# A change to a kernel

A Trainium2 kernel in raw Bass. Each change is traced through the code before it is run; then its result is given, and at the end why.

## The inputs

From the reference program:

~~~python
D_MODEL = 1024
BATCH = 1
SEQ = 512
DEPTH = 1
CHUNK = 64
Q_BLOCK = 128
SB_HEADS = 8
SB_HD = 64
SB_DIM = SB_HEADS * SB_HD
ML_HEADS = 4
ML_HD = 128
ML_DIM = ML_HEADS * ML_HD
CONV_W = 4
MEM_LEN = 256
MEM_HEADS = 4
MEM_HD = 128
MEM_DIM = MEM_HEADS * MEM_HD
N_BRANCH = 3
N_KEYS = 128
N_EXPERTS = N_KEYS * N_KEYS
PEER_HEADS = 8
PEER_QDIM = 256
PEER_HALF = PEER_QDIM // 2
PEER_TOPK = 16
PEER_BLOCK = 128
EPS = 1e-6
IN_COLS = 3 * SB_DIM + 3 * ML_DIM + 2 * ML_HEADS + ML_DIM + MEM_DIM + N_BRANCH * D_MODEL
kernel_name = "hybrid_stickbreak_mlstm_memxattn_peer"
_drawn_inputs = setup_inputs
def setup_inputs(seed: int = 0) -> dict:
    key = jax.random.key(seed)
    ks = jax.random.split(key, 26)
    def nrm(k, shape, scale):
        return jax.random.normal(k, shape, jnp.float32) * scale
    L = DEPTH
    return {
        "x": nrm(ks[0], (BATCH, SEQ, D_MODEL), 1.0),
        "mem": nrm(ks[1], (BATCH, MEM_LEN, D_MODEL), 1.0),
        "g_mix": 1.0 + nrm(ks[2], (L, D_MODEL), 0.1),
        "w_in": nrm(ks[3], (L, D_MODEL, IN_COLS), D_MODEL ** -0.5),
        "b_igate": nrm(ks[4], (L, ML_HEADS), 0.1),
        "b_fgate": 3.0 + nrm(ks[5], (L, ML_HEADS), 0.5),
        "conv_w": nrm(ks[6], (L, CONV_W, 2 * ML_DIM), 0.5),
        "conv_b": nrm(ks[7], (L, 2 * ML_DIM), 0.02),
        "ml_norm_g": 1.0 + nrm(ks[8], (L, ML_HD), 0.1),
        "mem_norm_g": 1.0 + nrm(ks[9], (L, D_MODEL), 0.1),
        "w_mem_kv": nrm(ks[10], (L, D_MODEL, 2 * MEM_DIM), D_MODEL ** -0.5),
        "q_norm_g": 1.0 + nrm(ks[11], (L, MEM_HD), 0.1),
        "k_norm_g": 1.0 + nrm(ks[12], (L, MEM_HD), 0.1),
        "w_sb_o": nrm(ks[13], (L, SB_DIM, D_MODEL), SB_DIM ** -0.5),
        "w_ml_o": nrm(ks[14], (L, ML_DIM, D_MODEL), ML_DIM ** -0.5),
        "w_mem_o": nrm(ks[15], (L, MEM_DIM, D_MODEL), MEM_DIM ** -0.5),
        "b_gate": nrm(ks[16], (L, N_BRANCH * D_MODEL), 0.1),
        "w_out": nrm(ks[17], (L, D_MODEL, D_MODEL), D_MODEL ** -0.5),
        "g_ffn": 1.0 + nrm(ks[18], (L, D_MODEL), 0.1),
        "w_peer_q": nrm(ks[19], (L, D_MODEL, PEER_HEADS * PEER_QDIM), D_MODEL ** -0.5),
        "peer_k1": nrm(ks[20], (L, PEER_HEADS, N_KEYS, PEER_HALF), PEER_HALF ** -0.5),
        "peer_k2": nrm(ks[21], (L, PEER_HEADS, N_KEYS, PEER_HALF), PEER_HALF ** -0.5),
        "peer_u": nrm(ks[22], (L, N_EXPERTS, D_MODEL), D_MODEL ** -0.5),
        "peer_v": nrm(ks[23], (L, N_EXPERTS, D_MODEL), 0.5),
    }
def setup_inputs(seed=0):
    import zlib
    import numpy as np
    out = dict(_drawn_inputs(seed))
    spreads = {}
    factors = {'b_igate': 64.0, 'conv_b': 3.348, 'q_norm_g': 3.16, 'k_norm_g': 3.259}
    for name, (base, spread) in spreads.items():
        noise = np.random.default_rng([zlib.crc32(name.encode()), seed]).standard_normal(out[name].shape)
        drawn = base * np.exp(spread * noise) if base else spread * noise
        out[name] = __import__('jax').numpy.asarray(drawn.astype(out[name].dtype))
    for name, factor in factors.items():
        out[name] = (out[name] * factor).astype(out[name].dtype)
    return out
~~~

## The kernel

This version passes the check below. Parts that the changes do not touch are left out, as marked.

~~~python
from contextlib import ExitStack
import concourse.bass as bass
import numpy as np
from concourse import mybir
F32 = mybir.dt.float32
F32R = mybir.dt.float32r
BF16 = mybir.dt.bfloat16
U32 = mybir.dt.uint32
ALU = mybir.AluOpType
ACT = mybir.ActivationFunctionType
AX = mybir.AxisListType
P = 128
T = 512
TT = T // P
D = 1024
KD = D // P
MEM = 256
MT = MEM // P
SBH, SBD = 8, 64
MLH = 4
NH = 4
HD = 128
BANK = 512
CAUSAL_AT = [0, 512, 1024, 896]
CAUSAL = 1280
EPS = 1e-6
HD_SCALE = HD ** -0.5
# ... lines 28 to 41 left out
PAIRS = SBH // 2
MASKED = -1.0e30
EARLY = (N_GATE + 8, N_GATE + 12, N_GATE + 16)
SPREAD = 128.0
KEEP = 1.0 - 1.0 / SPREAD
I_T, I_IF, I_N, I_KV, I_G, I_BR, I_OUT, I_PQ = 4, 20, 21, 37, 41, 65, 77, 85
# ... lines 48 to 78 left out
C_MIX, C_MEM, C_FFN, C_BGATE, C_CONVW, C_CONVB, C_MLG, C_QG, C_KG, NCOLS = 0, 8, 16, 24, 48, 80, 88, 89, 90, 91
def at_least(eng, sem, value):
    if isinstance(value, int) and value <= 0:
        return
    eng.wait_ge(sem, value)
def build(nc, A, out, gates_dram, pre_dram, acts_dram):
    ctx = ExitStack()
    with ctx:
        def sb(name, cols, dt=F32, rows=P):
            return ctx.enter_context(nc.sbuf_tensor(name, [rows, cols], dt))
        def sem(name):
            return ctx.enter_context(nc.semaphore(name))
# ... lines 91 to 105 left out
        def carve(name, at, size, dt=F32):
            assert at + size <= STORE, (name, at + size)
            with ExitStack() as held:
                if at:
                    held.enter_context(nc.sbuf_tensor("before_" + name, [P, at], F32))
                place[name] = held.enter_context(nc.sbuf_tensor(name, [P, size], dt))
            return place[name][:, :]
        def carve_r(name, at, size):
            return carve(name, at, size, F32R)
        xs = carve("xs", 0, 4096)
        mems = carve("mems", 4096, 2048)
        xT_r = carve_r("xT_r", 6144, 8192)
        w_raw = carve("w_raw", 14336, 4096)
        w_r = carve_r("w_r", 18432, 4096)
        projT = carve("projT", 22528, 8192)
        projT_r = carve_r("projT_r", 22528, 8192)
        sb_v = carve("sb_v", 30720, 2048)
        ml_v = carve("ml_v", 32768, TT * MLH * (HD + 1))
        ml_o = carve("ml_o", 34832, 2048)
        mem_q = carve("mem_q", 36880, 2048)
        y_sbT = carve("y_sbT", 38928, 2048)
        y_mlT = carve("y_mlT", 22528, 2048)
        y_memT = carve("y_memT", 43024, 2048)
        rows = carve("rows", 40976, 4096)
        wf_raw = carve("wf_raw", 50192, KD * MLH)
        r_all = carve("r_all", 40976, 2048)
        work = carve("work", 45072, 5120)
        memT_r = carve_r("memT_r", 46096, 4096)
        tri_r = carve_r("tri_r", 50704, P)
        ones_r = carve_r("ones_r", 50832, P)
        mask = carve("mask", 50960, P)
        ident_bf = carve("ident_bf", 51088, P, BF16)
        mask_bf = carve("mask_bf", 51152, P, BF16)
        rest_r = carve_r("rest_r", 51216, P)
        rstd_b = carve("rstd_b", 51344, T)
        w_y = carve_r("w_y", 36880, 4096)
        rstd_p = carve("rstd_p", 31744, T)
        mem_qT = carve("mem_qT", 0, 2048)
        mem_kT = carve("mem_kT", 2048, 1024)
        mem_k = carve("mem_k", 3072, 1024)
        mem_v = carve("mem_v", 4096, 1024)
        qk_squares = carve("qk_squares", 0, 3072)
# ... lines 148 to 153 stand in the diff
        x_again = carve("x_again", 26624, 4096)
        y_r = carve_r("y_r", 30720, 12288)
        gate_s = carve("gate_s", 45072, 4096)
        merged_r = carve_r("merged_r", 30720, 8192)
        h_res = carve("h_res", 0, 4096)
        hT_r = carve_r("hT_r", 4096, 8192)
        h_scaled = carve("h_scaled", 22528, 4096)
        junk = carve("junk", 43008, 1024)
        g_row = carve("g_row", 44032, 1024)
        g_line = carve("g_line", 45072, 1024)
        w_x = carve_r("w_x", 46096, 4096)
        u_raw = [carve(f"uraw{s}", at, 1024) for s, at in enumerate((12288, 13312, 22528, 23552))]
# ... lines 166 to 204 left out
        x_scaled = projT[:, 0:4096].rearrange("p (n t) -> p n t", t=256)
        mem_scaled = projT[:, 0:2048].rearrange("p (k t) -> p k t", t=MEM)
        qryT3 = qryT.rearrange("p (g t) -> p g t", t=T)
# ... lines 208 to 213 stand in the diff
        mem_v3 = mem_v.rearrange("p (t c) -> p t c", c=512)
        mem_qT3 = mem_qT.rearrange("p (h t) -> p h t", t=T)
        mem_kT3 = mem_kT.rearrange("p (h t) -> p h t", t=MEM)
        y_ml4 = y_ml.rearrange("p (t h c) -> p t h c", t=TT, c=HD)
        y_ml3 = y_ml.rearrange("p (t c) -> p t c", c=512)
        yT = [y.rearrange("p (g t) -> p g t", t=T) for y in (y_sbT, y_mlT, y_memT)]
        gate_s3 = gate_s.rearrange("p (s c) -> p s c", c=2 * T)
        conv_out = work[:, 0:1024].rearrange("p (s t) -> p s t", t=T)
        lk = [work[:, 0:CAUSAL], work[:, CAUSAL:2 * CAUSAL]]
# ... lines 223 to 228 stand in the diff
            return rows[0:4, n * T:(n + 1) * T]
        r_abs, r_f, r_lf, r_b, r_a, r_max, r_m, r_zero = (row(n) for n in range(8))
        r_all3 = r_all.rearrange("p (h t) -> p h t", t=T)
        S_X, S_Q, S_K, S_ML, S_H = 0, 6, 22, 30, 46
# ... lines 233 to 264 left out
        ps = ctx.enter_context(nc.psum_tensor("ps", [P, 8 * BANK], F32))
# ... lines 266 to 284 left out
        const_set, const_made = sem("const_set"), sem("const_made")
# ... lines 286 to 291 left out
        squared, rooted = sem("squared"), sem("rooted")
# ... lines 293 to 301 left out
        proj_out, n_out, pq_out, h_out, out_tile = sem("proj_out"), sem("n_out"), sem("pq_out"), sem("h_out"), sem("out_tile")
        pre_out, sig_done, br_used, gated = sem("pre_out"), sem("sig_done"), sem("br_used"), sem("gated")
# ... lines 304 to 323 stand in the diff
            sem("mpT_out"), sem("my_done"), sem("my_out"))
        h_rooted, h_normed, hT_done, hT_hi, hT_out = (
# ... lines 326 to 355 left out
        def _(pool):
            pool.memset(ident[:, :], 0.0).then_inc(const_set, 1)
            pool.memset(neg_tri[:, :], -1.0).then_inc(const_set, 1)
            pool.memset(neg_ones[:, :], -1.0).then_inc(const_set, 1)
            pool.memset(eps_col[:, :], EPS).then_inc(const_set, 1)
            pool.memset(ml_v4[:, :, :, HD:HD + 1], 1.0).then_inc(const_set, 1)
            pool.memset(mask, 0.0).then_inc(const_set, 1)
            pool.wait_ge(const_set, CONSTS)
            pool.affine_select(out=ident[:, :], in_=ident[:, :], compare_op=ALU.not_equal, fill=1.0, base=0,
                               pattern=[[-1, P]], channel_multiplier=1).then_inc(const_made, 1)
            pool.affine_select(out=neg_tri[:, :], in_=neg_tri[:, :], compare_op=ALU.is_ge, fill=0.0, base=0,
                               pattern=[[-1, P]], channel_multiplier=1).then_inc(const_made, 1)
            pool.affine_select(out=mask, in_=mask, compare_op=ALU.is_gt, fill=MASKED, base=0,
                               pattern=[[1, P]], channel_multiplier=-1).then_inc(const_made, 1)
            pool.iota(iota_top[:, :], pattern=[[1, TOPK]], base=0, channel_multiplier=0,
# ... lines 371 to 377 left out
            def low_ws(base, count):
                def four(o, m):
                    for q in range(m):
# ... lines 381 to 383 left out
                        pool.tensor_tensor(wr4[:, n % 2, 1, :], raw3[:, n % 4, :], wr4[:, n % 2, 0, :].bitcast(F32),
                                           ALU.subtract).then_inc(w_lo_ready, 1)
# ... lines 386 to 390 left out
            def low_one(n):
                pool.tensor_tensor(slot_of(n)[:, 1, :], raw3[:, n % 4, :], slot_of(n)[:, 0, :].bitcast(F32),
                                   ALU.subtract).then_inc(w_lo_ready, 1)
# ... lines 394 to 399 left out
            for n in range(2, 6):
                pool.wait_ge(w_hi_ready, n)
                at_least(pool, item_done, n - 3)
                low_one(n)
            low_ws(6, I_IF - 5)
            low_ws(I_IF + 2, I_KV - 1 - I_IF)
# ... lines 406 to 414 stand in the diff
                pool.wait_ge(w_hi_ready, n)
                if n >= I_PQ + 2:
                    pool.wait_ge(item_done, n - 3)
                s_ = slot_of(n)
                pool.tensor_tensor(s_[:, 1, :], raw3[:, n % 4, :], s_[:, 0, :].bitcast(F32),
                                   ALU.subtract).then_inc(w_lo_ready, 1)
# ... lines 421 to 424 left out
            for n in range(N_TOP):
                pool.wait_ge(u_hi, n + 1)
                pool.tensor_tensor(u2[n % 4][:, 1, :], u_raw[n % 4], u2[n % 4][:, 0, :].bitcast(F32),
                                   ALU.subtract).then_inc(u_lo, 1)
        @block.sync
        def _(sp):
# ... lines 431 to 448 left out
            sp.dma_start(wf_raw.rearrange("p (k c) -> p k c", c=MLH),
                         A["w"][weights_of(I_IF) + 1].rearrange("p (k c) -> p k c", c=P)[:, :, 0:MLH]).then_inc(if_in, 16)
# ... lines 451 to 463 left out
            sp.wait_ge(rows_made, 1)
# ... lines 465 to 590 left out
        def _(pe):
# ... lines 592 to 726 left out
            def gate_item(m):
                at_least(pe, pre_out, m - (m == GATE_ASIDE))
# ... lines 729 to 731 left out
                n_item(V_AT[j], V_AT[j] % 2, j, 4, mr4, MT)
                gate_item(j)
# ... lines 734 to 740 stand in the diff
                        at = (i * TT + t) * 4
                        ins = turn(bank(6)[:, at:at + 4], r[:, t * P:(t + 1) * P], 4)
                ins.then_inc(cols_turned, 1)
            def causal(s, kt, q0=None):
                q0 = kt if q0 is None else q0
                at = s * 3 * BANK + CAUSAL_AT[kt] + (q0 - kt) * P
                return ps[:, at:at + T - q0 * P]
            def part(buf, kt, q0=None, q1=TT):
                q0 = kt if q0 is None else q0
                return buf[:, CAUSAL_AT[kt] + (q0 - kt) * P:CAUSAL_AT[kt] + (q1 - kt) * P]
# ... lines 751 to 774 left out
            def sb_values(p):
# ... lines 776 to 781 left out
                ins.then_inc(y_done, 1)
# ... lines 783 to 794 left out
            pe.wait_ge(cols_out, 1)
            sb_values(PAIRS - 1)
            gate_item(16)
            def ml_scores(h):
                at_least(pe, num_out, h - 1)
                pe.wait_ge(ml_split_lo, 2 * h + 2)
                for w, (key, query) in enumerate(((4 + h, h), (12 + h, 8 + h))):
                    for kt in range(TT):
                        ins = pe.matmul(causal(h % 2, kt), projR3[:, key, kt * P:(kt + 1) * P],
                                        projR3[:, query, kt * P:T], start=w == 0 and kt != 3, stop=w == 1,
# ... lines 805 to 816 stand in the diff
                ml_scores(h + 1)
                gate_item(17 + h)
# ... lines 819 to 821 left out
            pe.wait_ge(qk_normed, 2)
            pe.wait_ge(num_out, MLH)
# ... lines 824 to 834 left out
            def mem_scores(h):
                at_least(pe, mexp_ready, h - 1)
                for t in range(TT):
                    at = (h % 2) * 2 * BANK + t * MEM
# ... lines 839 to 844 left out
            def turn_ml():
                pe.wait_ge(ml_normed, 2)
                for h in range(MLH):
# ... lines 848 to 850 left out
                    ins.then_inc(mlT_done, 1)
# ... lines 852 to 871 left out
            def branch(b):
                pe.wait_ge(y_hi, b + 1)
                for i in range(4):
# ... lines 875 to 879 left out
                    for w in range(2):
# ... lines 881 to 886 left out
                        for e in range(2):
                            for k in range(4):
                                at = (w * 4 + k) * T
# ... lines 890 to 1022 left out
            def gate_group(g, s):
                pe.wait_ge(oh_ready, g + 1)
                at_least(pe, gate_out, g if s % 4 == 0 else g - 2)
                for q in range(GT):
                    for w in range(2):
                        at = (2 + 2 * (s % 4 % 3)) * BANK + q * P
# ... lines 1029 to 1070 left out
        def _(act):
# ... lines 1072 to 1087 left out
            def high_w(n, q, back=2):
# ... lines 1089 to 1092 left out
                act.activation(slot_of(n)[:, 0, :], raw3[:, q, :], ACT.Copy, scale=KEEP).then_inc(w_hi_ready, 1)
            def high_x(k, side):
                act.wait_ge(turned, side * KD + k // 2 * 2 + 2)
                act.activation(side_of(xr4[:, 0], k, side), x_part(k, side), ACT.Copy,
                               scale=cols[:, C_MIX + k:C_MIX + k + 1]).then_inc(xT_hi, 1)
# ... lines 1098 to 1101 left out
            act.activation(wr4[:, 1, 0, :], raw3[:, 1, :], ACT.Copy, scale=KEEP).then_inc(w_one_hi, 1)
# ... lines 1103 to 1108 left out
            act.wait_ge(squared, 1)
            act.activation(roots[:, 0:TT], sums[:, 0:TT], ACT.Sqrt, bias=eps_col[:, :],
                           scale=1.0 / D).then_inc(rooted, 1)
            high_w(3, 3, back=4)
            def mem_high(k):
                act.wait_ge(turned, 2 * KD + k + 2)
                for i in (k, k + 1):
                    act.activation(mr4[:, 0, i, :], mem_part(i), ACT.Copy,
                                   scale=cols[:, C_MEM + i:C_MEM + i + 1]).then_inc(memT_hi, 1)
                for i in (k, k + 1):
                    act.wait_ge(memT_hi, i + 1)
                    act.activation(mem_scaled[:, i, :], mr4[:, 0, i, :].bitcast(F32), ACT.Copy,
                                   scale=SPREAD - 1.0).then_inc(mem_far, 1)
# ... lines 1122 to 1128 left out
            act.activation(roots[:, TT:S_Q], sums[:, TT:S_Q], ACT.Sqrt, bias=eps_col[:, :],
                           scale=1.0 / D).then_inc(rooted, 1)
# ... lines 1131 to 1136 left out
            for n in range(7, I_IF + 3):
                if n == I_IF:
                    act.wait_ge(if_in, 32)
                    act.wait_ge(w_in[I_IF % 4], (I_IF // 4 + 1) * 16)
                    link(act.activation(raw3[:, I_IF % 4, :].rearrange("p (k c) -> p k c", c=P)[:, :, 32:32 + MLH],
                                        wf_raw.rearrange("p (k c) -> p k c", c=MLH), ACT.Copy))
                high_w(n, n % 4)
                if n in SILU_BEHIND:
                    silu(SILU_BEHIND[n])
            act.wait_ge(if_rows, 1)
# ... lines 1147 to 1153 stand in the diff
                    if n > I_N + 2:
                        high_w(n, n % 4)
                    if (b, j) in SILU_AFTER:
# ... lines 1157 to 1165 stand in the diff
                return ps[:, s * 3 * BANK:s * 3 * BANK + CAUSAL]
            def ln_pair(p):
                act.wait_ge(z_ready, p + 1)
                link(act.activation(lk[0], region(0), ACT.Abs))
                for h in range(2):
# ... lines 1171 to 1173 left out
                    act.activation(lk[h], lk[h], ACT.Ln, bias=1.0).then_inc(ln_ready, 1)
            def hi_part(h):
                act.wait_ge(keep_ready, h + 1)
                act.activation(lkr[0][h % 2], lk[h % 2], ACT.Copy).then_inc(keep_hi, 1)
            def exp_part(h):
                act.wait_ge(suffix_done, h + 1)
                at_least(act, y_done, h // 2)
                act.activation(aw[h % 2], region(h % 2), ACT.Exp).then_inc(a_ready, 1)
            def high_ws(*ns):
                for n in ns:
                    high_w(n, n % 4)
# ... lines 1185 to 1190 stand in the diff
                ln_pair(p)
                n = I_G + GATES_IN_KV + 3 * p + 2
                hi_part(2 * p)
                hi_part(2 * p + 1)
                high_ws(n, n + 1)
                exp_part(2 * p)
                exp_part(2 * p + 1)
# ... lines 1198 to 1221 stand in the diff
            act.activation(y_r[:, 0:2048], y_sbT, ACT.Copy, scale=1.0 / SPREAD).then_inc(y_hi, 1)
            high_ws(I_G + 23)
            def mem_exp(h):
                act.wait_ge(mmax_ready, h + 1)
                at_least(act, mpT_done, h - 1)
                for t in range(TT):
                    at = (h % 2) * 2 * BANK + t * MEM
                    d = 8 + (h % 2) * 4 + t
                    ins = act.activation(probs[h % 2][:, t * MEM:(t + 1) * MEM], ps[:, at:at + MEM], ACT.Exp,
                                         bias=den[:, (h % 2) * 4 + t:(h % 2) * 4 + t + 1], accum_out=den[:, d:d + 1])
# ... lines 1232 to 1235 left out
            for h in range(NH):
                act.wait_ge(mpT_done, h + 1)
                at_least(act, my_done, h - 1)
                act.activation(probsT[:, h % 2, :, :], bank(4, 2).rearrange("p (m t) -> p m t", t=T),
                               ACT.Copy).then_inc(mpT_out, 1)
                if h + 2 < NH:
                    mem_exp(h + 2)
                elif h == 2:
                    for q in range(MLH):
                        act.wait_ge(mlT_done, q + 1)
                        act.activation(yT[1][:, q, :], bank(q), ACT.Copy,
                                       scale=cols[:, C_MLG:C_MLG + 1]).then_inc(mlT_out, 1)
            high_ws(I_G + 25)
            act.wait_ge(mlT_out, MLH)
            act.activation(y_r[:, 4096:6144], y_mlT, ACT.Copy, scale=1.0 / SPREAD).then_inc(y_hi, 1)
# ... lines 1251 to 1253 left out
            act.activation(y_r[:, 8192:10240], y_memT, ACT.Copy, scale=1.0 / SPREAD).then_inc(y_hi, 1)
# ... lines 1255 to 1261 left out
            def merged_hi(q):
                act.wait_ge(br_used, 18 + 2 * q)
                act.activation(merged_r[:, q * D:(q + 1) * D], bank(2 * q, 2), ACT.Copy,
                               scale=1.0 / SPREAD).then_inc(m_hi, 1)
# ... lines 1266 to 1292 left out
            def root_h(t):
                c_ = slice(S_H + t, S_H + t + 1)
                link(square_h(1, t))
                act.activation(roots[:, c_], sums[:, c_], ACT.Sqrt, bias=sums[:, S_H + 8 + t:S_H + 9 + t],
                               scale=1.0 / (D * SPREAD * SPREAD)).then_inc(h_rooted, 1)
            def scale_h(t):
                act.wait_ge(h_factors, t + 2)
                for b in range(2):
                    half = slice(b * BANK, (b + 1) * BANK)
                    act.activation(hs3[:, t, half], hs3[:, t, half], ACT.Copy,
                                   scale=rstd[:, S_H + t:S_H + t + 1]).then_inc(h_scaled_act, 1)
# ... lines 1304 to 1395 left out
        def _(dve):
# ... lines 1397 to 1402 left out
            dve.tensor_tensor(rest_r, neg_ones[:, :], neg_tri[:, :], ALU.subtract).then_inc(sb_consts, 1)
            def low_w(n):
                dve.wait_ge(w_hi_ready, max(n, 1))
                at_least(dve, item_done, n - 1)
                dve.tensor_tensor(wr4[:, n % 2, 1, :], raw3[:, n % 4, :], wr4[:, n % 2, 0, :].bitcast(F32),
                                  ALU.subtract).then_inc(w_lo_dve, 1)
# ... lines 1409 to 1412 left out
            dve.scalar_tensor_tensor(out=sb_v[:, 0:D], in0=xs3[:, 0, :], scalar=1.0, in1=xs3[:, 0, :],
                                     op0=ALU.mult, op1=ALU.mult, accum_out=sums[:, 0:1]).then_inc(squared, 1)
            dve.wait_ge(w_in[0], 16)
            dve.tensor_scalar(wr4[:, 0, 0, :], raw3[:, 0, :], KEEP, None, ALU.mult).then_inc(w_hi_ready, 1)
            low_w(0)
            def x_low(k, side):
# ... lines 1419 to 1421 left out
                dve.scalar_tensor_tensor(out=side_of(xr4[:, 1], k, side), in0=x_part(k, side), scalar=key_cols[:, k:k + 1],
                                         in1=x_scaled[:, n, :], op0=ALU.mult, op1=ALU.subtract).then_inc(xT_out, 1)
            def mem_low(k):
                dve.wait_ge(mem_far, k + 1)
                dve.scalar_tensor_tensor(out=mr4[:, 1, k, :], in0=mem_part(k), scalar=key_cols[:, KD + k:KD + k + 1],
                                         in1=mem_scaled[:, k, :], op0=ALU.mult, op1=ALU.subtract).then_inc(memT_out, 1)
# ... lines 1428 to 1430 left out
            dve.tensor_tensor(wr4[:, 1, 1, :], raw3[:, 1, :], wr4[:, 1, 0, :].bitcast(F32), ALU.subtract).then_inc(w_lo_dve, 1)
            for k in range(KD):
                x_low(k, 1)
            dve.wait_ge(rooted, 1)
# ... lines 1435 to 1437 left out
            def take_keys():
                dve.wait_ge(rooted, 2)
# ... lines 1440 to 1443 left out
                                      ALU.mult).then_inc(k_out, 1)
            def square_keys():
# ... lines 1446 to 1452 stand in the diff
                dve.wait_ge(proj_out, g + 1)
                at_least(dve, silu_done, g - 1)
                x_, y_ = projT3[:, 8 + g, :], conv_out[:, g % 2, :]
                w = [cols[:, C_CONVW + g * 4 + k:C_CONVW + g * 4 + k + 1] for k in range(4)]
                link(dve.tensor_scalar(y_, x_, w[3], cols[:, C_CONVB + g:C_CONVB + g + 1], ALU.mult, ALU.add))
# ... lines 1458 to 1480 left out
                    conv(CONV_AFTER[j])
            low_w(I_IF + 1)
# ... lines 1483 to 1489 stand in the diff
            link(dve.tensor_tensor_scan(r_b, r_lf, r_zero, 0.0, ALU.add, ALU.add))
            link(dve.scalar_tensor_tensor(out=r_a, in0=r_max, scalar=bif[:, 0:1], in1=r_b,
                                          op0=ALU.add, op1=ALU.subtract))
            link(dve.tensor_tensor_scan(r_max, r_a, r_a, 0.0, ALU.max, ALU.max))
            dve.tensor_tensor(r_m, r_b, r_max, ALU.add).then_inc(rows_made, 1)
# ... lines 1495 to 1515 left out
            for m in range(3):
                take_gate(m)
                low_w(I_KV + 3 + 2 * m)
                if m == 0:
# ... lines 1520 to 1526 stand in the diff
                                  ALU.mult).then_inc(n_out, 1)
            take_gate(3)
# ... lines 1529 to 1535 stand in the diff
            def norm_k():
                k_ = mem_k.rearrange("p (g c) -> p g c", c=HD)
                dve.tensor_tensor(k_, k_, spread(rstd[:, S_K:S_ML], 8, HD), ALU.mult).then_inc(qk_normed, 1)
            def region(s):
                return ps[:, s * 3 * BANK:s * 3 * BANK + CAUSAL]
            def keep(h):
# ... lines 1542 to 1548 left out
                for k in (2, 1):
                    at = CAUSAL_AT[k] + P
# ... lines 1551 to 1555 left out
            def low_part(h):
                dve.wait_ge(keep_hi, h + 1)
                dve.tensor_tensor(lkr[1][h % 2], lk[h % 2], lkr[0][h % 2].bitcast(F32), ALU.subtract).then_inc(keep_lo, 1)
            def take_y(p):
                dve.wait_ge(y_done, p + 1)
                dve.tensor_scalar(yT[0][:, p, :], bank(6), SPREAD, None, ALU.mult).then_inc(y_out, 1)
            def decay(h):
                if h == 0:
                    dve.wait_ge(row_in, 32)
                    dve.wait_ge(cols_out, 1)
                dve.wait_ge(*((suffix_done, SBH - 1 + h) if h < 2 else (y_done, PAIRS)))
                for kt in range(TT):
                    ins = dve.tensor_scalar(ew[h][:, CAUSAL_AT[kt]:CAUSAL_AT[kt] + T - kt * P],
                                            r_all3[:, h, kt * P:T],
                                            key_cols[:, kt * 4 + h:kt * 4 + h + 1], 0.0, ALU.subtract, ALU.max)
                ins.then_inc(d_ready, 1)
            def split_low(h):
                dve.wait_ge(ml_split_hi, 2 * h + 1)
                dve.scalar_tensor_tensor(out=projR3[:, 8 + h, :], in0=projR3[:, h, :].bitcast(F32), scalar=1.0 - SPREAD,
                                         in1=projT3[:, 8 + h, :], op0=ALU.mult, op1=ALU.add).then_inc(ml_split_lo, 1)
                dve.wait_ge(ml_split_hi, 2 * h + 2)
                dve.tensor_tensor(projR3[:, 12 + h, :], projT3[:, 12 + h, :], projR3[:, 4 + h, :].bitcast(F32),
                                  ALU.subtract).then_inc(ml_split_lo, 1)
# ... lines 1579 to 1582 left out
            for p in range(PAIRS):
# ... lines 1584 to 1593 left out
                if p == PAIRS - 1:
                    dve.wait_ge(cols_turned, 1)
                    dve.tensor_copy(key_cols[:, :], bank(6)[:, 0:32]).then_inc(cols_out, 1)
# ... lines 1597 to 1602 left out
                elif p == 1:
                    norm_k()
# ... lines 1605 to 1636 stand in the diff
                    split_low(3)
                    take_gate(18)
            dve.wait_ge(num_out, MLH)
# ... lines 1640 to 1646 stand in the diff
            def scale_ml(half):
                y_ = y_ml[:, half * D:(half + 1) * D].rearrange("p (g c) -> p g c", c=HD)
                dve.tensor_tensor(y_, y_, spread(rstd[:, S_ML + half * 8:S_ML + half * 8 + 8], 8, HD),
                                  ALU.mult).then_inc(ml_normed, 1)
            gate_ml()
            take_gate(21)
            dve.wait_ge(ml_factors, 2)
# ... lines 1654 to 1666 left out
            def low_y(b):
                dve.wait_ge(y_hi, b + 1)
                dve.scalar_tensor_tensor(out=y_r[:, b * 4096 + 2048:(b + 1) * 4096],
                                         in0=y_r[:, b * 4096:b * 4096 + 2048].bitcast(F32), scalar=1.0 - SPREAD,
                                         in1=(y_sbT, y_mlT, y_memT)[b], op0=ALU.mult, op1=ALU.add).then_inc(y_lo, 1)
# ... lines 1672 to 1677 left out
            for h in range(NH):
# ... lines 1679 to 1685 left out
                dve.tensor_scalar(yT[2][:, h, :], bank(6), SPREAD, None, ALU.mult).then_inc(my_out, 1)
# ... lines 1687 to 1774 left out
            def top16(vals, idx, width, src, src2):
                n = len(vals)
                def at(x, g):
# ... lines 1778 to 1982 left out
~~~

## The check

Each version is built for the chip and then run in the instruction-level simulator with its race detector on. The run must end, and the outputs must be finite and agree with the reference within bounds. A version can fail by a data race, a semaphore race, a deadlock, NaN or inf, wrong values, a read of memory that it has not written, or a refusal by the build. The simulator fills memory that was never written with NaN and refuses most reads of bytes that still belong to an earlier tile.

## Change 1, to the kernel above

~~~diff
--- before.py
+++ after.py
@@ -148,6 +148,10 @@
         lk_hi = carve_r("lk_hi", 0, 2 * CAUSAL)
         lk_lo = carve_r("lk_lo", 45072, 2 * CAUSAL)
         pre_stage = carve("pre_stage", 5120, 1024)
+        aw_r = carve_r("aw_r", 45072 + 2 * CAUSAL, 2 * CAUSAL)
+        ml_v_wide = carve("ml_v_wide", 32768, TT * MLH * (HD + 1) + 1)
+        ml_v_low = carve_r("ml_v_low", 32768, TT * MLH * (HD + 1) + 1)
+        ml_v_high = [carve_r(f"ml_v_high{t}", at, MLH * (HD + 1) + 1) for t, at in enumerate((43024, 43552, 44080, 30720))]
         y_ml = carve("y_ml", 40976, 2048)
         squares = carve("squares", 24576, 2048)
         mergedT = carve("mergedT", 22528, 4096)
@@ -208,6 +212,7 @@
         keysT3 = keysT.rearrange("p (g k) -> p g k", k=NKEYS)
         sb_v3 = sb_v.rearrange("p (t c) -> p t c", c=512)
         ml_v4 = ml_v.rearrange("p (t h c) -> p t h c", t=TT, c=HD + 1)
+        ml_v_parts = (ml_v_high, [ml_v_low[:, t * MLH * (HD + 1):] for t in range(TT)])
         ml_o3 = ml_o.rearrange("p (t c) -> p t c", c=512)
         mem_q3 = mem_q.rearrange("p (t c) -> p t c", c=512)
         mem_k3 = mem_k.rearrange("p (t c) -> p t c", c=512)
@@ -223,6 +228,8 @@
         lkr = [(x[:, 0:CAUSAL], x[:, CAUSAL:2 * CAUSAL]) for x in (lk_hi, lk_lo)]
         aw = [work[:, 2 * CAUSAL:3 * CAUSAL], work[:, 3 * CAUSAL:4 * CAUSAL]]
         ew = lk + aw
+        ew_hi = [lkr[0][h % 2] for h in range(MLH)]
+        ew_lo = [lkr[1][0], lkr[1][1], aw_r[:, 0:CAUSAL], aw_r[:, CAUSAL:2 * CAUSAL]]
         probs = [work[:, 0:1024], work[:, 1024:2048]]
         probsT = work[:, 2048:4096].rearrange("p (s m t) -> p s m t", s=2, t=T)
         def row(n):
@@ -304,20 +311,20 @@
         pre_stored = [sem(f"pre_stored{s}") for s in range(2)]
         pre_back = [sem(f"pre_back{s}") for s in range(4)]
         y_hi, y_lo, m_hi, m_lo = sem("y_hi"), sem("y_lo"), sem("m_hi"), sem("m_lo")
-        if_ln = sem("if_ln")
-        rows_made, thr_made, cols_turned, cols_out = sem("rows_made"), sem("thr_made"), sem("cols_turned"), sem("cols_out")
+        rows_made, if_made, cols_turned, cols_out = sem("rows_made"), sem("if_made"), sem("cols_turned"), sem("cols_out")
         conv_done, silu_done, x_far = sem("conv_done"), sem("silu_done"), sem("x_far")
-        qk_squared, qk_rooted, qk_normed = sem("qk_squared"), sem("qk_rooted"), sem("qk_normed")
+        qk_normed = sem("qk_normed")
         z_ready, ln_ready, keep_ready = sem("z_ready"), sem("ln_ready"), sem("keep_ready")
         sb_consts, keep_hi, keep_lo = sem("sb_consts"), sem("keep_hi"), sem("keep_lo")
         abs_ready = sem("abs_ready")
         suffix_done, a_ready, y_done, y_out = sem("suffix_done"), sem("a_ready"), sem("y_done"), sem("y_out")
         ml_split_hi, ml_split_lo = sem("ml_split_hi"), sem("ml_split_lo")
+        v_split_hi, v_split_lo, weighed, weighed_hi = sem("v_split_hi"), sem("v_split_lo"), sem("weighed"), sem("weighed_hi")
         s_ready, d_ready, e_ready, e_masked, w_ready, num_done, num_out = (
             sem("s_ready"), sem("d_ready"), sem("e_ready"), sem("e_masked"), sem("w_ready"), sem("num_done"),
             sem("num_out"))
-        ml_squared, ml_factors, ml_normed, mlT_done, mlT_out = (
-            sem("ml_squared"), sem("ml_factors"), sem("ml_normed"), sem("mlT_done"), sem("mlT_out"))
+        ml_factors, ml_normed, mlT_done, mlT_out = (
+            sem("ml_factors"), sem("ml_normed"), sem("mlT_done"), sem("mlT_out"))
         qkT_done, qkT_out = sem("qkT_done"), sem("qkT_out")
         ms_ready, mmax_ready, mexp_ready, mp_ready, mpT_done, mpT_out, my_done, my_out = (
             sem("ms_ready"), sem("mmax_ready"), sem("mexp_ready"), sem("mp_ready"), sem("mpT_done"),
@@ -406,9 +413,18 @@
             for n in V_AT[1:]:
                 low_ws(n, 1)
             low_ws(I_G + GATES_IN_KV, 14)
+            def low_v(t):
+                pool.wait_ge(v_split_hi, t + 1)
+                n = MLH * (HD + 1)
+                at_least(pool, v_split_lo, t)
+                pool.tensor_tensor(ml_v_low[:, t * n:t * n + n], ml_v[:, t * n:t * n + n],
+                                   ml_v_high[t][:, 0:n].bitcast(F32), ALU.subtract).then_inc(v_split_lo, 1)
             for h in range(MLH):
                 pool.wait_ge(e_ready, h + 1)
                 keep_causal(ew[h], e_masked)
+                if h < 2:
+                    low_v(2 * h)
+                    low_v(2 * h + 1)
             low_ws(I_G + 18, I_PQ - 1 - I_G - 18)
             pool.wait_ge(h_normed, TT)
             for n in range(I_PQ, I_PQ + 4):
@@ -734,7 +750,7 @@
             pe.wait_ge(n_out, 4 * TT + MT)
             pe.wait_ge(sb_consts, 5)
             def turn_rows():
-                pe.wait_ge(thr_made, 1)
+                pe.wait_ge(if_made, 2)
                 pe.wait_ge(y_out, PAIRS - 1)
                 for i, r in enumerate((r_a, r_m)):
                     for t in range(TT):
@@ -805,12 +821,15 @@
                                         skip_group_check=True)
                 ins.then_inc(s_ready, 1)
             def ml_values(h):
+                pe.wait_ge(v_split_lo, TT)
                 pe.wait_ge(w_ready, h + 1)
                 for t in range(TT):
-                    at = (h % 2 * 3 + t // 2) * BANK + (t % 2) * (HD + 1)
+                    at = (h % 2 * 3 + t // 2) * BANK + (t % 2) * (HD + 2)
                     for kt in range(t + 1):
-                        ins = pe.matmul(ps[:, at:at + HD + 1], part(ew[h], kt, t, t + 1), ml_v4[:, kt, h, :],
-                                        start=kt == 0, stop=kt == t)
+                        for w, weights in enumerate((ew_hi[h], ew_lo[h])):
+                            ins = pe.matmul(ps[:, at:at + HD + 2], part(weights, kt, t, t + 1),
+                                            ml_v_parts[w][kt][:, h * (HD + 1):h * (HD + 1) + HD + 2],
+                                            start=kt + w == 0, stop=kt == t and w == 1)
                 ins.then_inc(num_done, 1)
             for h in (0, 2):
                 ml_scores(h)
@@ -1147,7 +1166,7 @@
             link(act.activation(r_abs, r_zero, ACT.Abs, bias=bif[:, 1:2]))
             link(act.activation(r_abs, r_abs, ACT.Exp, scale=-1.0))
             high_w(I_N + 2, (I_N + 2) % 4)
-            act.activation(r_abs, r_abs, ACT.Ln, bias=1.0).then_inc(if_ln, 1)
+            act.activation(r_abs, r_abs, ACT.Ln, bias=1.0).then_inc(if_made, 1)
             for b in range(4):
                 for j in range(4):
                     n = I_N + 4 * b + j + 2
@@ -1157,9 +1176,9 @@
                         silu(SILU_AFTER[b, j])
             for n in range(I_KV + 2, I_G + GATES_IN_KV):
                 high_w(n, n % 4)
-            act.wait_ge(qk_squared, 2)
+            act.wait_ge(squared, 3)
             act.activation(roots[:, S_Q:S_ML], sums[:, S_Q:S_ML], ACT.Sqrt, bias=eps_col[:, :],
-                           scale=1.0 / HD).then_inc(qk_rooted, 1)
+                           scale=1.0 / HD).then_inc(rooted, 1)
             high_w(I_G + 4, (I_G + 4) % 4)
             high_w(I_G + 5, (I_G + 5) % 4)
             def region(s):
@@ -1185,6 +1204,13 @@
             def split_high(h):
                 act.activation(projR3[:, h, :], projT3[:, 8 + h, :], ACT.Copy, scale=1.0 / SPREAD).then_inc(ml_split_hi, 1)
                 act.activation(projR3[:, 4 + h, :], projT3[:, 12 + h, :], ACT.Copy, scale=KEEP).then_inc(ml_split_hi, 1)
+            def high_v(t):
+                n = MLH * (HD + 1)
+                act.activation(ml_v_high[t], ml_v_wide[:, t * n:t * n + n + 1], ACT.Copy, scale=KEEP).then_inc(v_split_hi, 1)
+            def high_e(h):
+                act.wait_ge(weighed, h + 1)
+                at_least(act, num_done, h - 1)
+                act.activation(ew_hi[h], ew[h], ACT.Copy, scale=1.0 / SPREAD).then_inc(weighed_hi, 1)
             act.wait_ge(silu_done, 8)
             act.preload_act_table_set("natural_log_exp_and_others")
             for p in range(PAIRS):
@@ -1198,24 +1224,35 @@
                 high_ws(n + 2)
                 if p == 0:
                     act.wait_ge(rows_made, 1)
-                    act.activation(r_m, r_m, ACT.Exp, scale=-1.0).then_inc(thr_made, 1)
+                    act.activation(r_m, r_m, ACT.Exp, scale=-1.0).then_inc(if_made, 1)
                 if p < PAIRS - 1:
                     split_high(p)
             for h in range(MLH):
                 act.wait_ge(d_ready, h + 1)
                 act.activation(ew[h], ew[h], ACT.Exp, scale=-1.0).then_inc(e_ready, 1)
                 if h == 0:
+                    act.wait_ge(cols_turned, 1)
+                    for t in range(TT - 1):
+                        high_v(t)
+                if h == 1:
                     split_high(MLH - 1)
+                    act.wait_ge(y_done, PAIRS)
+                    high_v(TT - 1)
+            for h in range(2):
+                high_e(h)
             high_ws(I_G + 18, I_G + 19)
             act.activation(ml_o, ml_o, ACT.Sigmoid).then_inc(ml_factors, 1)
-            high_ws(I_G + 20, I_G + 21, I_G + 22)
+            high_ws(I_G + 20)
+            for h in range(2, MLH):
+                high_e(h)
+            high_ws(I_G + 21, I_G + 22)
             act.wait_ge(qk_normed, 2)
             for h in range(NH):
                 act.wait_ge(qkT_done, h + 1)
                 act.activation(mem_qT3[:, h, :], bank(h), ACT.Copy, scale=qg_scaled[:, 0:1]).then_inc(qkT_out, 1)
             act.wait_ge(qkT_done, NH + 1)
             act.activation(mem_kT, bank(4, 2), ACT.Copy, scale=cols[:, C_KG:C_KG + 1]).then_inc(qkT_out, 1)
-            act.wait_ge(ml_squared, 1)
+            act.wait_ge(squared, 4)
             act.activation(roots[:, S_ML:S_H], sums[:, S_ML:S_H], ACT.Sqrt, bias=eps_col[:, :],
                            scale=1.0 / HD).then_inc(ml_factors, 1)
             act.wait_ge(y_out, PAIRS)
@@ -1446,7 +1483,7 @@
                 dve.wait_ge(k_out, MT)
                 link(dve.tensor_tensor(qk_squares[:, 2048:3072], mem_k, mem_k, ALU.mult))
                 dve.tensor_reduce(sums[:, S_K:S_ML], qk_squares[:, 2048:3072].rearrange("p (g c) -> p g c", c=HD), AX.X,
-                                  ALU.add).then_inc(qk_squared, 1)
+                                  ALU.add).then_inc(squared, 1)
             dve.wait_ge(row_in, 16)
             link(dve.tensor_copy(rstd_b.rearrange("q (t p) -> q t p", p=P), rstd_p.rearrange("q (p t) -> q t p", p=P)))
             def conv(g):
@@ -1483,7 +1520,7 @@
             dve.wait_ge(item_done, I_N)
             dve.tensor_tensor(r_zero, bank(0)[32:32 + MLH, :], rstd_b[32:32 + MLH, :], ALU.mult).then_inc(if_rows, 1)
             dve.tensor_tensor(r_max, bank(0)[0:MLH, :], rstd_b[0:MLH, :], ALU.mult).then_inc(if_rows, 1)
-            dve.wait_ge(if_ln, 1)
+            dve.wait_ge(if_made, 1)
             link(dve.tensor_scalar(r_f, r_zero, bif[:, 1:2], 0.0, ALU.add, ALU.min))
             dve.memset(r_zero, 0.0)
             link(dve.tensor_tensor(r_lf, r_f, r_abs, ALU.subtract))
@@ -1520,7 +1557,7 @@
                     dve.wait_ge(n_out, 4 * TT)
                     link(dve.tensor_tensor(qk_squares[:, 0:2048], mem_q, mem_q, ALU.mult))
                     dve.tensor_reduce(sums[:, S_Q:S_K], qk_squares[:, 0:2048].rearrange("p (g c) -> p g c", c=HD), AX.X,
-                                      ALU.add).then_inc(qk_squared, 1)
+                                      ALU.add).then_inc(squared, 1)
             dve.wait_ge(item_done, V_AT[3] + 1)
             for t in range(MT):
                 dve.tensor_scalar(mem_v3[:, t, :], bank(4 + t), rstd[:, TT + t:TT + t + 1], None,
@@ -1529,7 +1566,7 @@
             def spread(col, n, m):
                 return col.unsqueeze(2).broadcast_to([P, n, m])
             def norm_q():
-                dve.wait_ge(qk_rooted, 1)
+                dve.wait_ge(rooted, 3)
                 link(dve.reciprocal(rstd[:, S_Q:S_ML], roots[:, S_Q:S_ML]))
                 q_ = mem_q.rearrange("p (g c) -> p g c", c=HD)
                 dve.tensor_tensor(q_, q_, spread(rstd[:, S_Q:S_K], 16, HD), ALU.mult).then_inc(qk_normed, 1)
@@ -1605,32 +1642,37 @@
             decay(1)
             take_y(PAIRS - 1)
             decay(2)
+            decay(3)
             take_gate(16)
-            decay(3)
+            split_low(2)
             def weigh(h):
                 dve.wait_ge(e_masked, h + 1)
                 dve.wait_ge(s_ready, h + 1)
-                dve.scalar_tensor_tensor(out=ew[h], in0=region(h % 2), scalar=HD_SCALE * SPREAD, in1=ew[h],
-                                         op0=ALU.mult, op1=ALU.mult).then_inc(w_ready, 1)
+                dve.scalar_tensor_tensor(out=ew[h], in0=region(h % 2), scalar=HD_SCALE * SPREAD * SPREAD, in1=ew[h],
+                                         op0=ALU.mult, op1=ALU.mult).then_inc(weighed, 1)
+            def low_e(h):
+                dve.wait_ge(weighed_hi, h + 1)
+                dve.scalar_tensor_tensor(out=ew_lo[h], in0=ew_hi[h].bitcast(F32), scalar=1.0 - SPREAD, in1=ew[h],
+                                         op0=ALU.mult, op1=ALU.add).then_inc(w_ready, 1)
             def divide(h):
                 dve.wait_ge(num_done, h + 1)
                 base = h % 2 * 3 * BANK
-                d_ = ps[:, base:base + 2 * BANK].rearrange("p (a b) -> p a b", b=BANK)[:, :, HD:2 * HD + 2:HD + 1]
+                d_ = ps[:, base:base + 2 * BANK].rearrange("p (a b) -> p a b", b=BANK)[:, :, HD:2 * HD + 3:HD + 2]
                 m_ = key_cols[:, 16 + h:32:4].rearrange("p (a b) -> p a b", b=2)
                 o_ = den[:, 0:4].rearrange("p (a b) -> p a b", b=2)
                 link(dve.scalar_tensor_tensor(out=o_, in0=d_, scalar=-1.0, in1=m_, op0=ALU.mult, op1=ALU.max))
                 link(dve.tensor_tensor(o_, o_, d_, ALU.max))
                 link(dve.reciprocal(den[:, 4:8], den[:, 0:4]))
                 for t in range(TT):
-                    at = (h % 2 * 3 + t // 2) * BANK + (t % 2) * (HD + 1)
+                    at = (h % 2 * 3 + t // 2) * BANK + (t % 2) * (HD + 2)
                     ins = dve.tensor_scalar(y_ml4[:, t, h, :], ps[:, at:at + HD], den[:, 4 + t:5 + t], None, ALU.mult)
                 ins.then_inc(num_out, 1)
             for h in (0, 2):
                 weigh(h)
                 weigh(h + 1)
+                low_e(h)
+                low_e(h + 1)
                 take_gate(17 + h)
-                if h == 0:
-                    split_low(2)
                 divide(h)
                 divide(h + 1)
                 if h == 0:
@@ -1640,7 +1682,7 @@
             link(dve.tensor_tensor(squares, y_ml, y_ml, ALU.mult))
             take_gate(20)
             dve.tensor_reduce(sums[:, S_ML:S_H], squares.rearrange("p (g c) -> p g c", c=HD), AX.X,
-                              ALU.add).then_inc(ml_squared, 1)
+                              ALU.add).then_inc(squared, 1)
             def gate_ml():
                 dve.wait_ge(ml_factors, 1)
                 link(dve.scalar_tensor_tensor(out=y_ml, in0=y_ml, scalar=SPREAD, in1=ml_o, op0=ALU.mult, op1=ALU.mult))
~~~

### Trace

1. Hunks in order.
 - Carves: `aw_r` 47632..50192; `ml_v_wide` and `ml_v_low` 32768..34833; `ml_v_high` at 43024, 43552, 44080 and 30720, 517 columns each.
 - Views: `ml_v_parts`, `ew_hi` (halves of `lk_hi`), `ew_lo` (`lk_lo`, `aw_r`).
 - Semaphores: five removed (`if_ln`, `thr_made`, `qk_squared`, `qk_rooted`, `ml_squared`), five added (`if_made`, `v_split_hi`, `v_split_lo`, `weighed`, `weighed_hi`).
 - Pool: `low_v`, two calls after each of the first two `keep_causal`.
 - PE: `turn_rows` waits `if_made` 2; `ml_values` makes two fp32r matmuls per tile, 130 columns wide.
 - ACT: renamed waits, `high_v`, `high_e`, and a new order around the sigmoid.
 - DVE: renamed increments, `decay(3)` and `split_low(2)` earlier, `weigh` scaled by SPREAD twice, `low_e`, and `divide` with stride 130.

2. Merged semaphores. `if_made`: ACT's Ln gives 1. DVE waits 1, then makes `rows_made`; ACT waits that, and its Exp gives 2, which PE awaits. No other increment can meet either wait. `rooted`: ACT gives 1 (x), 2 (mem), 3 (q and k), and `norm_q` waits 3. `squared`: the printed DVE increments are x (1), keys and q (2 and 3), and `squares` (4); the waits are 1, 3 and 4. The mem squares stand in left-out lines; the printed increments fit the counts only if those do not touch `squared`. All printed increments are on DVE, in program order. No fault shows. The semaphore total is unchanged.

3. Do `ew_hi` and `ew_lo` hit live bytes? `lk_lo` is 45072..47632, exactly `work[:, 0:2560]`, so `ew_lo[0]` and `ew_lo[1]` lie on `ew[0]` and `ew[1]`. `aw_r` is exactly `work[:, 2560:5120]`, so heads 2 and 3 match. `low_e` writes in place over `in1`, index for index, after `weighed_hi` says ACT has read it. `ew_hi` lies in 0..2560, last read by the suffix matmuls; `decay(1)` waited `suffix_done` 8 before `weigh(0)`, so `high_e(0)` is later. Reuse: `high_e(2)` waits `num_done` 1 and `high_e(3)` waits 2, which is when heads 0 and 1 have been consumed. `mem_qT` at 0 is written after `qkT_done`, and the printed PE `num_out, MLH` wait precedes those turns. Clean.

4. Do the `ml_v_high` buffers hit live bytes? Row n of `rows` starts at 40976 + 512n, so 43024..44597 covers `r_a`, `r_max`, `r_m` and the start of `r_zero`. `r_a` and `r_m` are read by `turn_rows`; `act.wait_ge(cols_turned, 1)` closes that. The source of `r_all` leaves the rows in a left-out DMA, and `d_ready` 1 follows `row_in` 32, by which time `r_all` has landed. `y_ml` ends at 43024. The fourth buffer, 30720..31237, is in `sb_v`, whose last reader is `sb_values(3)`; `act.wait_ge(y_done, PAIRS)` precedes it. `y_memT` and `y_r` are written after `num_out` MLH has been passed by DVE or PE.

5. Pool's in-place split, n = 516. `high_v(0)` reads 0..517, `high_v(1)` 516..1033, `high_v(3)` 1548..2065. `low_v(t)` writes 516t..516t+516 after `v_split_hi` t+1. The shared column 516 is read by `high_v(0)` and `high_v(1)`, and overwritten only by `low_v(1)`, after count 2. No race. `ml_v` was written by DVE ahead of `d_ready`, and the ones column by Pool's own memset.

6. Column 2064 is `ml_o[:, 0]`. `high_v(3)` reads it after DVE filled `ml_o` (before `d_ready`). PE reads it as `ml_v_low` only at h = 3, kt = 3 (1548 + 387 + 130 = 2065). Could that race with the in-place Sigmoid? PE waits `w_ready` 4, which needs `weighed_hi` 4 from `high_e(3)`, and that follows the Sigmoid in ACT's stream. The Trainium skill gives ScalarE's queue as strict FIFO, and `decay` already signals four writes by the last one's increment. The PE read therefore comes after the write. The column is finite and feeds only the 130th output column, which nobody reads. It was written under an F32 name, yet the read is of F32R type and the bytes are written.

7. PSUM and shapes. t = 0 and 1 sit at 0 and 130 of a bank, ending at 260, within 512. Each t's chain starts with `kt + w == 0` and ends with `kt == t and w == 1` before the next, so the second start clears the bits of a finished group, which the skill's PSUM page says leaves data alone. Denominators are at 128 and 258; `HD:2 * HD + 3:HD + 2` is 128:259:130, which picks both. Scores in the bank were read by `weigh` before `w_ready`. Heads alternate banks 0..2 and 3..5, so `divide(0)` and `ml_values(1)` use different banks. Both matmul operands are F32R, at most 128 columns stationary and 130 moving.

8. Arithmetic. Let hi = e/128 + d, lo = e − 127·hi = e/128 − 127d, vh = 127v/128 + f, vl = v/128 − f. Then hi·vh + lo·vl = e·v/128 + 128·d·f. The first-order errors cancel, and the extra SPREAD in `weigh` restores the former scale. `m_` is compared at the same scale as before.

9. Deadlock? Pool after `e_ready` 1 needs `v_split_hi` 2, given by ACT right after the first Exp; `low_v(3)` needs ACT's `y_done` wait, met by `sb_values(3)`, which depends on `a_ready`, already made. `split_low(2)` needs `ml_split_hi` 6, made at p = 2. ACT then reaches `high_e(0)`, awaiting `weighed` 1: `s_ready` 1 comes from PE after `gate_item(16)`, whose lows Pool made before the `e_ready` loop. `low_e(0)` and `low_e(1)` follow ACT's `high_e`.

10. Second half. `high_ws(I_G + 20)` now precedes `high_e(2)`. By the two-slot weight ring it needs gate item 18, whose PE line is left out, but DVE takes it before `weigh(2)` (`take_gate(18)` under `h == 0`), so PE must run it before `ml_values(2)`. `high_e(2)` then waits `weighed` 3, which needs `ml_scores(2)` on `num_out` 1. `high_ws(I_G + 21, I_G + 22)` stays behind `high_e(3)`; the printed `gate_item(19)` uses weights `I_G + 19`, made earlier. Placing 21 before `high_e(2)` would only have tied it to item 19, so the new order is the freer one. No cycle is found.

11. Moved DVE work. `decay(3)` before `take_gate(16)` waits only `y_done` PAIRS, so `aw[1]` is free. `high_e` reads all 1280 columns; the four `decay` pieces cover 0..512, 512..896, 896..1024 and 1024..1280.

12. Weighing. The riskiest new access is PE's read of `ml_o[:, 0]` through `ml_v_low`, closed by `weighed_hi` from `high_e(3)` standing behind the Sigmoid. The left-out `squared` increments and the left-out gate item remain open. A pass is the forecast.

Verdict before the run: it passes the check (chance of passing: 77 in 100).

### Result

The version read memory that it had not written, or went out of bounds.

~~~text
RuntimeError: Attempt to read data for sbuf tensor ml_v_wide (id: 90) accessed memory that's potentially conflicting with
  - ml_v (line 111, 
~~~

## Trying a fix

The message, cut after "line 111,", refuses a read through `ml_v_wide` (id 90) of bytes held by `ml_v`; the line number belongs to `ml_v`. `high_v` takes its source from `ml_v_wide`, a name nothing writes, while `ml_v4` filled those columns. The added carve and `high_v` set this off. The same slip stands in `ml_values`: at h = 3, kt = 3 it reads columns 1935..2065 of `ml_v_low`, and column 2064 was written only as `ml_o`. A repair must read each byte under its writer's name and keep 130 columns. Filling column 2064 would destroy `ml_o[:, 0]`. Starting head 3 one column earlier, 386..516 of each block, needs no outside column; its values then start at PSUM column 1, so `divide` must shift too.

~~~diff
--- before.py
+++ after.py
@@ -150,7 +150,6 @@
         pre_stage = carve("pre_stage", 5120, 1024)
         aw_r = carve_r("aw_r", 45072 + 2 * CAUSAL, 2 * CAUSAL)
-        ml_v_wide = carve("ml_v_wide", 32768, TT * MLH * (HD + 1) + 1)
-        ml_v_low = carve_r("ml_v_low", 32768, TT * MLH * (HD + 1) + 1)
-        ml_v_high = [carve_r(f"ml_v_high{t}", at, MLH * (HD + 1) + 1) for t, at in enumerate((43024, 43552, 44080, 30720))]
+        ml_v_low = carve_r("ml_v_low", 32768, TT * MLH * (HD + 1))
+        ml_v_high = [carve_r(f"ml_v_high{t}", at, MLH * (HD + 1)) for t, at in enumerate((43024, 43552, 44080, 30720))]
         y_ml = carve("y_ml", 40976, 2048)
         squares = carve("squares", 24576, 2048)
@@ -829,5 +828,5 @@
                         for w, weights in enumerate((ew_hi[h], ew_lo[h])):
                             ins = pe.matmul(ps[:, at:at + HD + 2], part(weights, kt, t, t + 1),
-                                            ml_v_parts[w][kt][:, h * (HD + 1):h * (HD + 1) + HD + 2],
+                                            ml_v_parts[w][kt][:, h * (HD + 1) - h // 3:h * (HD + 1) - h // 3 + HD + 2],
                                             start=kt + w == 0, stop=kt == t and w == 1)
                 ins.then_inc(num_done, 1)
@@ -1207,5 +1206,5 @@
             def high_v(t):
                 n = MLH * (HD + 1)
-                act.activation(ml_v_high[t], ml_v_wide[:, t * n:t * n + n + 1], ACT.Copy, scale=KEEP).then_inc(v_split_hi, 1)
+                act.activation(ml_v_high[t], ml_v[:, t * n:t * n + n], ACT.Copy, scale=KEEP).then_inc(v_split_hi, 1)
             def high_e(h):
                 act.wait_ge(weighed, h + 1)
@@ -1658,5 +1657,5 @@
                 dve.wait_ge(num_done, h + 1)
                 base = h % 2 * 3 * BANK
-                d_ = ps[:, base:base + 2 * BANK].rearrange("p (a b) -> p a b", b=BANK)[:, :, HD:2 * HD + 3:HD + 2]
+                d_ = ps[:, base:base + 2 * BANK].rearrange("p (a b) -> p a b", b=BANK)[:, :, HD + h // 3:2 * HD + 3 + h // 3:HD + 2]
                 m_ = key_cols[:, 16 + h:32:4].rearrange("p (a b) -> p a b", b=2)
                 o_ = den[:, 0:4].rearrange("p (a b) -> p a b", b=2)
@@ -1666,5 +1665,5 @@
                 for t in range(TT):
                     at = (h % 2 * 3 + t // 2) * BANK + (t % 2) * (HD + 2)
-                    ins = dve.tensor_scalar(y_ml4[:, t, h, :], ps[:, at:at + HD], den[:, 4 + t:5 + t], None, ALU.mult)
+                    ins = dve.tensor_scalar(y_ml4[:, t, h, :], ps[:, at + h // 3:at + h // 3 + HD], den[:, 4 + t:5 + t], None, ALU.mult)
                 ins.then_inc(num_out, 1)
             for h in (0, 2):
~~~

`high_v` now reads only `ml_v`, and PE reads only columns that `high_v` and `low_v` wrote under the names used. Heads 0 to 2 end at column 388 of a block, head 3 at 516. Head 3's denominators move to 129 and 259, and both `divide` slices follow. No wait or count changes. The remaining risk is a fault in the new split or in left-out lines that the early stop hid; a pass is likelier than not. Chance of passing: 80 in 100.

The patched version passed the check.

The pass confirms that the refused read is gone and that head 3's shifted window agrees with both shifted slices in `divide`. It does not prove the `ml_values` shift needed, since no run tested a hunk alone, and the patched version was not run on a chip. The patch cures the fault for the check and gives up nothing: waits, counts and the two-part product stay, and head 3's spare column is now head 2's ones column.

## Why change 1 failed

The rule comes from the check's description: most reads are refused when their bytes still belong to another tensor, here even at the same address with the same dtype. Before the change, the name that filled the values was also the name that read them: Pool set the ones column through `ml_v4`, a view of `ml_v`, and the matmul took `ml_v4[:, kt, h, :]`, 129 columns that never left the tensor.

By the code, the reported read would give a chip the same fp32 bytes, if the left-out lines fill `ml_v` on DVE before `d_ready`, as the trace takes it (not run).

On a chip. Only the checker objects to this; by the code and the pages no harm to the result on a chip follows (not run).

The trace in hindsight. Step 5 stopped short: its "No race" is not shown false, but ownership was not asked. It closed with "`ml_v` was written by DVE ahead of `d_ready`", without asking who writes `ml_v_wide`. The printed carve, the single read in `high_v` and the stated refusal of bytes belonging to an earlier tile were enough.

Step 6 met the same question and dismissed it: "It was written under an F32 name, yet the read is of F32R type and the bytes are written". Written bytes are not enough. The read of column 2064 through `ml_v_low` would likely be refused too (not run); the patched version keeps every head's window inside its own block.

Step 12 called the PE read of `ml_o[:, 0]` the riskiest new access and forecast a pass, but the read that the run refused was the one in `high_v`. The recounted column sums, and the algebra of step 8, hold.

To carry over. When a change reads through a tensor name that overlaps another, check that every byte read was last written under that same name, including any extra column that falls in a neighbouring tensor.
